# A change to a kernel

A Trainium2 kernel in raw Bass. Each change is traced through the code before it is run; then its result is given, and at the end why.

## The inputs

From the reference program:

~~~python
D_MODEL = 1024
BATCH = 1
SEQ = 512
DEPTH = 2
N_MIXERS = 2
N_POOL_LAYERS = (DEPTH + 1) // 2
N_SGU_LAYERS = DEPTH // 2
POOL_WINDOWS = (2, 4, 8, 16)
POOL_GROUPS = 4
POOL_WIDTH = D_MODEL
POOL_GROUP_DIM = POOL_WIDTH // POOL_GROUPS
SGU_CHUNK = 128
SGU_HEADS = 4
SGU_WIDTH = 2 * D_MODEL
SGU_HEAD_DIM = SGU_WIDTH // SGU_HEADS
N_EXPERTS = 64
TOP_K = 8
N_GROUPS = 8
TOPK_GROUPS = 4
EXPERT_DIM = D_MODEL // 4
SHARED_DIM = EXPERT_DIM
ROUTED_SCALE = 2.5
EXPERT_BLOCK = 128
DEEPNORM_ALPHA = (2 * DEPTH) ** 0.25
DEEPNORM_BETA = (8 * DEPTH) ** -0.25
LN_EPS = 1e-5
kernel_name = "hybrid_pool_sgu_moe_deepnorm"
_drawn_inputs = setup_inputs
def setup_inputs(seed: int = 0) -> dict:
    key = jax.random.key(seed)
    keys = iter(jax.random.split(key, 32))
    def nrm(shape, scale):
        return jax.random.normal(next(keys), shape, jnp.float32) * scale
    beta = DEEPNORM_BETA
    return {
        "x": nrm((BATCH, SEQ, D_MODEL), 1.0),
        "pool_w_in": nrm((N_POOL_LAYERS, D_MODEL, POOL_WIDTH), D_MODEL ** -0.5),
        "pool_w_grp": nrm((N_POOL_LAYERS, POOL_GROUPS, POOL_GROUP_DIM, POOL_GROUP_DIM), POOL_GROUP_DIM ** -0.5),
        "pool_scale": 1.0 + nrm((N_POOL_LAYERS, POOL_WIDTH), 0.1),
        "pool_w_out": nrm((N_POOL_LAYERS, POOL_WIDTH, D_MODEL), beta * POOL_WIDTH ** -0.5),
        "sgu_w_in": nrm((N_SGU_LAYERS, D_MODEL, 2 * SGU_WIDTH), D_MODEL ** -0.5),
        "sgu_b_in": nrm((N_SGU_LAYERS, 2 * SGU_WIDTH), 0.02),
        "sgu_ln_g": 1.0 + nrm((N_SGU_LAYERS, SGU_WIDTH), 0.1),
        "sgu_ln_b": nrm((N_SGU_LAYERS, SGU_WIDTH), 0.02),
        "sgu_w_s": nrm((N_SGU_LAYERS, SGU_HEADS, SGU_CHUNK, SGU_CHUNK), SGU_CHUNK ** -0.5),
        "sgu_b_s": 1.0 + nrm((N_SGU_LAYERS, SGU_HEADS, SGU_CHUNK), 0.1),
        "sgu_w_out": nrm((N_SGU_LAYERS, SGU_WIDTH, D_MODEL), beta * SGU_WIDTH ** -0.5),
        "ln_mix_g": 1.0 + nrm((DEPTH, D_MODEL), 0.1),
        "ln_mix_b": nrm((DEPTH, D_MODEL), 0.02),
        "moe_w_router": nrm((DEPTH, D_MODEL, N_EXPERTS), D_MODEL ** -0.5),
        "moe_router_bias": nrm((DEPTH, N_EXPERTS), 0.01),
        "moe_w_gate": nrm((DEPTH, N_EXPERTS, D_MODEL, EXPERT_DIM), D_MODEL ** -0.5),
        "moe_w_up": nrm((DEPTH, N_EXPERTS, D_MODEL, EXPERT_DIM), D_MODEL ** -0.5),
        "moe_w_down": nrm((DEPTH, N_EXPERTS, EXPERT_DIM, D_MODEL), beta * EXPERT_DIM ** -0.5),
        "moe_sh_gate": nrm((DEPTH, D_MODEL, SHARED_DIM), D_MODEL ** -0.5),
        "moe_sh_up": nrm((DEPTH, D_MODEL, SHARED_DIM), D_MODEL ** -0.5),
        "moe_sh_down": nrm((DEPTH, SHARED_DIM, D_MODEL), beta * SHARED_DIM ** -0.5),
        "ln_ffn_g": 1.0 + nrm((DEPTH, D_MODEL), 0.1),
        "ln_ffn_b": nrm((DEPTH, D_MODEL), 0.02),
    }
def setup_inputs(seed=0):
    import zlib
    import numpy as np
    out = dict(_drawn_inputs(seed))
    spreads = {}
    factors = {'sgu_b_in': 3.479, 'sgu_ln_b': 4.292}
    for name, (base, spread) in spreads.items():
        noise = np.random.default_rng([zlib.crc32(name.encode()), seed]).standard_normal(out[name].shape)
        drawn = base * np.exp(spread * noise) if base else spread * noise
        out[name] = __import__('jax').numpy.asarray(drawn.astype(out[name].dtype))
    for name, factor in factors.items():
        out[name] = (out[name] * factor).astype(out[name].dtype)
    return out
~~~

## The kernel

This version passes the check below. Parts that the changes do not touch are left out, as marked.

~~~python
from contextlib import ExitStack
import concourse.bass as bass
from concourse import mybir
ALU = mybir.AluOpType
ACT = mybir.ActivationFunctionType
AX = mybir.AxisListType
F32 = mybir.dt.float32
F32R = mybir.dt.float32r
U32 = mybir.dt.uint32
I32 = mybir.dt.int32
P = 128
BANK = 512
# ... lines 13 to 16 left out
ROWS = 4
WAYS = 4
LATE = 4096
COLS = 4
# ... lines 21 to 25 left out
def wait(eng, sem, value):
    if isinstance(value, int) and value <= 0:
        return
    eng.wait_ge(sem, value)
def hybrid_trunk(nc, x, pool_w_in, pool_w_grp, pool_scale, pool_w_out, sgu_w_in, sgu_b_in, sgu_ln_g, sgu_ln_b,
                 sgu_w_s, sgu_b_s, sgu_w_out, ln_mix_g, ln_mix_b, moe_w_router, moe_router_bias, moe_w_gate,
                 moe_w_up, moe_w_down, moe_sh_gate, moe_sh_up, moe_sh_down, ln_ffn_g, ln_ffn_b, out):
    _, S, D = x.shape
    DEPTH, E, _, F = moe_w_gate.shape
    T = S // P
    K = D // P
    J = F // P
    TOP = 8
    NG = 8
    EG = E // NG
    TOPG = 4
    SW = sgu_w_in.shape[2] // 2
    KS = SW // P
# ... lines 44 to 49 stand in the diff
    LAG = 4
    LAST_BODY = (E - AHEAD) // WAYS
    RAW = (3, 4, 5, 0, 1, 2)
# ... lines 53 to 57 left out
    for l in range(DEPTH):
# ... lines 59 to 64 left out
    split_units = [(l, m) for l in range(DEPTH) for m in range(RAW_UNITS[l]) if (l, m) != (0, GROUP_UNIT)]
# ... lines 66 to 68 left out
    with ExitStack() as ctx:
        def sb(name, shape, dt=F32):
            return ctx.enter_context(nc.sbuf_tensor(name, shape, dt))
        def sem(name):
            return ctx.enter_context(nc.semaphore(name))
        ps = [ctx.enter_context(nc.psum_tensor(f"ps{i}", [P, BANK], F32)) for i in range(8)]
# ... lines 75 to 80 left out
        x_tok = sb("x_tok", [P, T, D])
        xT_at = next_place()
        xT = sb("xT", [P, K, S])
        ident = sb("ident", [P, P])
        before = sb("before", [P, P])
        ones = sb("ones", [P, P])
# ... lines 87 to 89 left out
        wr = sb("wr", [P, DEPTH, K, E])
        rb = sb("rb", [P, DEPTH, E])
        scale_col = sb("scale_col", [P, K])
        sgu_cols = sb("sgu_cols", [P, 3, KS])
# ... lines 94 to 100 left out
        counts_i = sb("counts_i", [P, E], I32)
# ... lines 102 to 144 left out
        sh_sil, at = area(at, J, S)
        sh_hT, at = area(at, J, S)
# ... lines 147 to 150 left out
        scores, r_at = area(y_at, T, E)
# ... lines 152 to 162 left out
        chosen, r_at = area(r_at, T, E)
# ... lines 164 to 167 left out
        most, r_at = area(r_at, 1)
        assert r_at <= end_rows
        xT_high = alias("xT_high", xT_at, [P, K, S])
        xT_low = alias("xT_low", ring_at + 4 * UNIT * 6, [P, K, S])
        w_high = [alias(f"w_high{i}", ring_at + 4 * UNIT * (8 + 2 * i), [P, UNIT]) for i in range(2)]
        w_low = [alias(f"w_low{i}", ring_at + 4 * UNIT * (9 + 2 * i), [P, UNIT]) for i in range(2)]
        yT_high = alias("yT_high", work_at + 4 * yT_at, [P, K, S])
        yT_low = alias("yT_low", work_at + 4 * (yT_at + K * S), [P, K, S])
        gT_high = alias("gT_high", work_at + 4 * T * SW, [P, KS, S])
        gT_low = alias("gT_low", work_at, [P, T, SW])
        onehot = alias("onehot", work_at + 4 * onehot_at, [P, 2, T, CAP])
        table = alias("table", work_at + 4 * table_at, [P, T, E * COLS])
        hT_high = alias("hT_high", work_at + 4 * hT_at, [P, 2, J, CAP])
        hT_low = alias("hT_low", work_at + 4 * hT_low_at, [P, 2, J, CAP])
        down_high = alias("down_high", xT_at, [P, 2, UNIT])
        down_low = alias("down_low", ring_at, [P, RING, UNIT])
        landed = [sem(f"landed{i}") for i in range(RING)]
        consts = sem("consts")
# ... lines 186 to 192 stand in the diff
        out_stored = sem("out_stored")
        carrier = sem("carrier")
        high_ok, low_ok = sem("high_ok"), sem("low_ok")
        out_used = sem("out_used")
        z_ps, z_sb, pooled_ok, grp_ps, grp_hi, grp_sb = map(sem, ("z_ps", "z_sb", "pooled_ok", "grp_ps", "grp_hi", "grp_sb"))
        bias_in = [sem("bias_in0"), sem("bias_in1")]
        v_ps, v_add, v_sb, v_var, v_std, v_ok = map(sem, ("v_ps", "v_add", "v_sb", "v_var", "v_std", "v_ok"))
        ws_in, ws_cut, ws_ps, ws_ok, wsum_ps, wsum_ok = map(sem, ("ws_in", "ws_cut", "ws_ps", "ws_ok", "wsum_ps", "wsum_ok"))
        u_ps, u_sb, sp_ps, gated_ok = map(sem, ("u_ps", "u_sb", "sp_ps", "gated_ok"))
        names = ("mix_ps mix_res "
                 "x1_stored table_ok shg_ps sh_sil_ok sh_h_ok shy_ps base_ok "
                 "o_w o_onehot o_idx_ps o_idx o_gath o_gathered o_t o_xgt_a o_xgt_b o_h o_silu o_hok o_y o_ya o_yb o_scat o_scattered o_done").split()
        L = [{n: sem(f"{n}_{l}") for n in names} for l in range(DEPTH)]
        onehot_ok, idx_ps, idx_ok, t_ps, xgt_a, xgt_b, h_ps, silu_ok, h_ok, y_ps, ya, yb = map(
            sem, ("onehot_ok", "idx_ps", "idx_ok", "t_ps", "xgt_a", "xgt_b", "h_ps", "silu_ok", "h_ok", "y_ps", "ya", "yb"))
        h_step, down_high_ok, down_low_ok = map(sem, ("h_step", "down_high_ok", "down_low_ok"))
        gathered = [sem(f"gathered{i}") for i in range(WAYS)]
        scattered = [sem(f"scattered{i}") for i in range(WAYS)]
        rows_in = [sem(f"rows_in{i}") for i in range(ROWS)]
        logit_ps, score_ok, chosen_ok, pos_ps, slots_ok, zeroed = map(
            sem, ("logit_ps", "score_ok", "chosen_ok", "pos_ps", "slots_ok", "zeroed"))
        norm_var, norm_std, norm_done = map(sem, ("norm_var", "norm_std", "norm_done"))
        x_turned, xT_a, xT_b = map(sem, ("x_turned", "xT_a", "xT_b"))
        def expert_unit(l, i, r, k):
# ... lines 217 to 222 stand in the diff
            l, m = split_units[n]
            q = m - (RAW_UNITS[l] - OUT_UNITS[l])
# ... lines 225 to 247 left out
        def _(sp):
# ... lines 249 to 260 left out
            def wait_raw_used(l, m):
                if (l, m) == (0, GROUP_UNIT):
                    sp.wait_ge(grp_ps, K)
                else:
                    sp.wait_ge(low_ok, split_no[l, m] + 1)
            def last_raw(l, place):
                return max(m for m in range(RAW_UNITS[l]) if raw_at[l, m][0] == place)
            def load(l, i, r, k, w):
                place, _ = expert_unit(l, 0, r, k)
                src = w[l, bass.ds(count(i, r), 1)].rearrange("o (p c) f -> p (o c f)", p=P)
                sp.dma_start(ring[:, place, :], src).then_inc(landed[place], 16)
            def load_gate_up(l, i, r):
                wait(sp, h_ps, nth(l, i, r) - WAYS + 1)
                load(l, i, r, 0, moe_w_gate)
                load(l, i, r, 1, moe_w_up)
            def load_down(l, i, r):
                wait(sp, y_ps, nth(l, i, r) - WAYS + 1)
                load(l, i, r, 2, moe_w_down)
            def load_rows(l):
                wait_scattered(sp, l)
                sp.wait_ge(L[l]["o_done"], 1)
                picks = picked_dram[l].rearrange("(t p k) d -> t p (k d)", t=T, k=TOP)
                for n in range(T * TOP // 2):
                    g = l * T * TOP // 2 + n
                    wait(sp, rows_used, (g - ROWS + 1 if n >= ROWS else 0))
                    half = n % (TOP // 2)
                    sp.dma_start(rows[n % ROWS], picks[n // (TOP // 2), :, half * 2 * D:(half + 1) * 2 * D]
                                 ).then_inc(rows_in[n % ROWS], 16)
            EARLY = 3
            for l in range(DEPTH):
                s = L[l]
                for m, (kind, src) in enumerate(mixer_sources(l)):
# ... lines 293 to 297 left out
                    elif l > 0:
                        sp.wait_ge(y_ps if place % 3 == 2 else h_ps, l * E - (WAYS - 1 if place >= 3 else 0))
                    dst = ring[:, place, :].rearrange("p (c f) -> p c f", c=K if kind == "w" else 2)
# ... lines 301 to 307 stand in the diff
                                 w[l].rearrange("(p c) f -> p c f", p=P)).then_inc(landed[k], 16)
                for r in range(WAYS):
                    for k, w in enumerate((moe_w_gate, moe_w_up, moe_w_down)):
                        place = expert_unit(l, 0, r, k)[0]
# ... lines 312 to 318 stand in the diff
                            sp.wait_ge(s["mix_ps"], 2 * T)
                        load(l, 0, r, k, w)
                load_gate_up(l, 0, WAYS)
                with sp.Fori(1, E // WAYS - 1) as body:
# ... lines 323 to 330 left out
                sp.wait_ge(s["table_ok"], 2)
                n_most = sp.value_load(most_i[0:1, 0:1], min_val=0, max_val=S)
                with sp.If(n_most > CAP):
                    sp.wait_ge(y_ps, E * (l + 1))
                    with sp.Fori(0, E) as e:
                        n_e = sp.value_load(counts_i[0:1, bass.ds(e, 1)], min_val=0, max_val=S)
                        with sp.If(n_e > CAP):
                            for k, w in enumerate((moe_w_gate, moe_w_up, moe_w_down)):
                                src = w[l, bass.ds(e, 1)].rearrange("o (p c) f -> p (o c f)", p=P)
                                sp.dma_start(ring[:, k, :], src).then_inc(s["o_w"], 16)
                            sp.wait_ge(s["o_y"], e * (PASSES - 1) + (PASSES - 1))
                            sp.sem_inc(carrier, 1)
                        with sp.Else():
                            sp.sem_inc(s["o_w"], 48)
# ... lines 345 to 349 left out
            for t in range(T):
                sp.wait_ge(norm_done, (2 * DEPTH - 1) * T + t + 1)
                sp.dma_start(out[0, t * P:(t + 1) * P, :], x_tok[:, t, :]).then_inc(out_stored, 16)
            sp.wait_ge(out_stored, 16 * T)
        @block.gpsimd
        def _(pool):
            gp = nc.gpsimd
            gp.memset(ident[:, :], 0.0).then_inc(const_step, 1)
            gp.memset(before[:, :], 1.0).then_inc(const_step, 1)
            gp.memset(lower[:, :, :], 1.0).then_inc(const_step, 1)
            gp.memset(ones[:, :], 1.0).then_inc(consts, 1)
# ... lines 361 to 380 left out
            def load_gain_shift(q, g, b):
                pool.dma_start(gain_of(q)[:, 0, :], g.partition_broadcast(P)).then_inc(gain_in, 16)
                pool.dma_start(gain_of(q)[:, 1, :], b.partition_broadcast(P)).then_inc(gain_in, 16)
# ... lines 384 to 393 left out
            def gather(l, i, r):
# ... lines 395 to 398 left out
                def move(n):
                    pool.indirect_dma_start(
                        out=xg[0:n, b, :], out_offset=None, in_=x1_dram[l][:, :],
                        in_offset=bass.IndirectOffsetOnAxis(ap=token_idx[b][0:n, :], axis=0),
                        bounds_check=last_token, oob_is_err=False).then_inc(gathered[b], 16)
                by_size(l, i, r, move)
            def scatter(l, i, r):
# ... lines 406 to 409 left out
                def move(n):
                    pool.indirect_dma_start(
                        out=picked_dram[l][:, :],
                        out_offset=bass.IndirectOffsetOnAxis(ap=row_idx[b][0:n, :], axis=0),
                        in_=y_sb[0:n, b, :], in_offset=None,
                        bounds_check=last_row, oob_is_err=False).then_inc(scattered[b], 16)
                by_size(l, i, r, move)
# ... lines 417 to 422 stand in the diff
                    pool.dma_start(ws_raw, sgu_w_s[0].rearrange("h i j -> i h j")).then_inc(ws_in, 16)
                    pool.dma_start(bs_row.rearrange("p h i -> p (h i)"),
                                   sgu_b_s[0].rearrange("h i -> (h i)").partition_broadcast(P)).then_inc(ws_in, 16)
                    for u in range(8):
                        if u >= 2:
                            pool.wait_ge(v_add, T * (u - 1))
                        pool.dma_start(v_bias[:, u % 2, :], sgu_b_in[0, SW + u * 256:SW + (u + 1) * 256]
                                       .partition_broadcast(P)).then_inc(bias_in[u % 2], 16)
# ... lines 431 to 436 left out
                for t in range(T):
                    pool.wait_ge(norm_done, 2 * l * T + t + 1)
                    pool.dma_start(x1_dram[l][t * P:(t + 1) * P, :], x_tok[:, t, :]).then_inc(s["x1_stored"], 16)
# ... lines 440 to 445 left out
                pool.wait_ge(s["table_ok"], 2)
# ... lines 447 to 460 left out
                with pool.If(n_most > CAP):
                    wait_scattered(pool, l)
                    pool.reg_mov(passed, 0)
                    with pool.Fori(0, E) as e:
                        n_e = pool.value_load(counts_i[0:1, bass.ds(e, 1)], min_val=0, max_val=S)
                        with pool.If(n_e > CAP):
                            for p in range(PASSES - 1):
# ... lines 468 to 480 left out
                                pool.indirect_dma_start(
                                    out=picked_dram[l][:, :],
                                    out_offset=bass.IndirectOffsetOnAxis(ap=row_idx[0][0:CAP, :], axis=0),
# ... lines 484 to 495 left out
        def _(act):
            sc = nc.scalar
            chain = [0]
            def link(ins):
# ... lines 500 to 514 stand in the diff
                    act.wait_ge(x_turned, q * T + t + 1)
# ... lines 516 to 522 stand in the diff
                act.wait_ge(landed[place], there)
                if n >= 2:
                    wait_split_used(act, n - 2)
                sc.activation(w_high[n % 2][:, :], ring[:, place, :], ACT.Copy).then_inc(high_ok, 1)
            def norm(q):
                for t in range(T):
# ... lines 529 to 531 left out
                    sc.activation(std[:, t:t + 1], mv[:, t, 1:2], ACT.Sqrt, bias=eps[:, 0:1]).then_inc(norm_std, 1)
            def split_down_high(l, i, r):
# ... lines 534 to 537 left out
                sc.activation(down_high[:, r % 2, :], ring[:, place, :], ACT.Copy).then_inc(down_high_ok, 1)
            def silu(l, i, r):
# ... lines 540 to 542 left out
                sc.activation(sil[:, r % 2, :], ps[r % 2][:, 0:J * CAP], ACT.Silu).then_inc(silu_ok, 1)
            def xgt_half(l, i, r):
# ... lines 545 to 547 left out
                sc.activation(xgT[:, r % 2, 0:4, :], ps[4][:, 0:4 * CAP].rearrange("p (c n) -> p c n", c=4),
                              ACT.Copy).then_inc(xgt_a, 1)
            def y_half(l, i, r):
# ... lines 551 to 555 left out
                sc.activation(y_sb[0:CAP, b, 0:HALF], ps[2][0:CAP, :], ACT.Copy,
                              scale=slots[0:CAP, bass.ds(count(i, r) * 3 + 2, 1)]).then_inc(ya, 1)
            for l in range(DEPTH):
                s = L[l]
                if l == 0:
                    split_high(0)
# ... lines 562 to 567 stand in the diff
                                      scale=scale_col[:, jd:jd + 1]).then_inc(grp_hi, 1)
                    for j in range(K):
                        act.wait_ge(z_ps, j + 1)
                        if j == 0:
                            act.wait_ge(small, SMALL_ALL)
                        if j >= 2:
                            act.wait_ge(pooled_ok, j - 1)
                        sc.activation(z_pad[:, j % 2, 16:], ps[j % 4][:, :], ACT.Copy).then_inc(z_sb, 1)
# ... lines 576 to 584 left out
                else:
                    act.wait_ge(ws_ps, 1)
                    sc.activation(wsT[:, :, :], ps[6][:, :].rearrange("p (h n) -> p h n", h=HEADS), ACT.Copy).then_inc(ws_ok, 1)
                    act.wait_ge(wsum_ps, 1)
                    sc.activation(ws_sum[:, :, :], ps[7][:, :].rearrange("p (h n) -> p h n", h=HEADS), ACT.Copy).then_inc(wsum_ok, 1)
                    for u in range(8):
                        for t in range(T):
                            act.wait_ge(v_add, u * T + t + 1)
                            blk = v_tok[:, t, u * 256:(u + 1) * 256]
                            sc.activation(blk, blk, ACT.Gelu_apprx_tanh).then_inc(v_sb, 1)
                        split_high(SPLITS[0] + u + 2)
                    for j in range(KS):
                        if j == 1:
                            for t in range(T):
                                act.wait_ge(v_var, t + 1)
                                sc.activation(std[:, t:t + 1], mv[:, t, 1:2], ACT.Sqrt, bias=eps[:, 0:1]).then_inc(v_std, 1)
# ... lines 601 to 603 left out
                        sc.activation(gT[:, j, :], ps[4 + j % 2][:, :], ACT.Gelu_apprx_tanh,
                                      bias=sgu_cols[:, 0, j:j + 1]).then_inc(u_sb, 1)
                        if j % 2 == 1:
                            split_high(SPLITS[0] + 8 + j // 2 + 2)
                    for q in range(2, OUT_UNITS[1]):
                        split_high(SPLITS[0] + 16 + q)
# ... lines 610 to 620 stand in the diff
                        silu(l, 0, i + 1)
                    xgt_half(l, 0, i + 2)
# ... lines 623 to 639 left out
                with act.If(n_most > CAP):
                    with act.Fori(0, E) as e:
                        n_e = act.value_load(counts_i[0:1, bass.ds(e, 1)], min_val=0, max_val=S)
                        with act.If(n_e > CAP):
                            for p in range(PASSES - 1):
                                q = e * (PASSES - 1) + p
                                act.wait_ge(s["o_t"], q + 1)
                                sc.activation(xgT[:, 0, 0:4, :], ps[4][:, 0:4 * CAP].rearrange("p (c n) -> p c n", c=4),
                                              ACT.Copy).then_inc(s["o_xgt_a"], 1)
                                act.wait_ge(s["o_h"], q + 1)
                                sc.activation(sil[:, 0, :], ps[0][:, 0:J * CAP], ACT.Silu).then_inc(s["o_silu"], 1)
                                act.wait_ge(s["o_y"], q + 1)
                                act.sem_inc(carrier, 1)
                                sc.activation(y_sb[0:CAP, 0, 0:HALF], ps[2][0:CAP, :], ACT.Copy,
                                              scale=slots[0:CAP, bass.ds(e * 3 + 2, 1)]).then_inc(s["o_ya"], 1)
# ... lines 655 to 663 left out
                if l + 1 < DEPTH:
# ... lines 665 to 668 left out
        def _(dve):
            ve = nc.vector
            chain = [0]
            def link(ins):
                chain[0] += 1
                ins.then_inc(dve_step, 1)
# ... lines 675 to 681 stand in the diff
                        continue
                    dve.wait_ge(xT_a, q * T + t + 1)
                    for half in range(2):
                        at = (slice(None), slice(4 * half, 4 * half + 4), slice(t * P, (t + 1) * P))
                        m = ve.tensor_tensor(xT_low[at], banks[half], xT_high[at].bitcast(F32), ALU.subtract)
                    m.then_inc(xT_b, 1)
# ... lines 688 to 693 left out
            def norm_stats(q, t):
                for h in range(2):
                    link(ve.bn_stats(stats[:, t, h, :], x_tok[:, t, h * HALF:(h + 1) * HALF]))
                ve.bn_aggr(mv[:, t, :], stats[:, t, 0:2, :].rearrange("p a b -> p (a b)")).then_inc(norm_var, 1)
            def norm_apply(q, t):
# ... lines 699 to 705 left out
                ve.scalar_tensor_tensor(out=xt, in0=xt, scalar=rstd[:, t:t + 1], in1=gain_of(q)[:, 1, :],
                                        op0=ALU.mult, op1=ALU.add).then_inc(norm_done, 1)
# ... lines 708 to 721 left out
            def product(l, i, r):
# ... lines 723 to 727 left out
                ve.tensor_tensor(h, h, ps[r % 2][:, J * CAP:2 * J * CAP], ALU.mult).then_inc(h_step, 1)
# ... lines 729 to 743 left out
            def y_half(l, i, r):
# ... lines 745 to 749 left out
                ve.tensor_scalar(y_sb[0:CAP, b, HALF:D], ps[3][0:CAP, :], slots[0:CAP, bass.ds(e * 3 + 2, 1)], None,
                                 ALU.mult).then_inc(yb, 1)
            def route(l):
                s = L[l]
                dve.wait_ge(score_ok, l + 1)
# ... lines 755 to 784 left out
                columns = table[:, :, :].rearrange("p t (e k) -> p t e k", k=COLS)
                link(ve.tensor_tensor(scores, scores, grec.unsqueeze(2).to_broadcast([P, T, E]), ALU.mult))
                link(ve.tensor_copy(columns[:, :, :, 2], scores))
                ve.tensor_tensor(columns[:, :, :, 3], scores, columns[:, :, :, 2].bitcast(F32), ALU.subtract)
                m = ve.tensor_copy(columns[:, :, :, 0], tok_id[:, :].unsqueeze(2).to_broadcast([P, T, E]))
                m.then_inc(chosen_ok, 1)
                src, step = chosen, 1
                spare = [cum_a, cum_b]
                while step < E:
                    dst = spare[0]
                    ve.tensor_copy(dst[:, :, 0:step], src[:, :, 0:step])
                    link(ve.tensor_tensor(dst[:, :, step:], src[:, :, step:], src[:, :, 0:E - step], ALU.add))
                    src, step = dst, 2 * step
                    spare.reverse()
                dst = spare[0]
                link(ve.tensor_tensor(dst, src, chosen, ALU.subtract))
                link(ve.tensor_tensor(columns[:, :, :, 1], dst, tok_row[:, :].unsqueeze(2).to_broadcast([P, T, E]), ALU.add))
            def place_tokens(l):
# ... lines 803 to 814 stand in the diff
                m = ve.tensor_scalar(edge[:, g, :], edge[:, g, :], 1.0 / w, float(w), ALU.max, ALU.mult)
            link(m)
            for l in range(DEPTH):
# ... lines 818 to 820 left out
                turn(2 * l)
                if l == 0:
                    split_low(1)
                    def y_low(jd):
                        dve.wait_ge(grp_hi, jd + 1)
                        ve.scalar_tensor_tensor(out=yT_low[:, jd, :], in0=ps[4 + jd % 2][:, :],
                                                scalar=scale_col[:, jd:jd + 1], in1=yT_high[:, jd, :].bitcast(F32),
                                                op0=ALU.mult, op1=ALU.subtract).then_inc(grp_sb, 1)
                    for j in range(K):
# ... lines 830 to 833 left out
                        for n in range(g + 1):
                            step, b = 1 << n, spare[n % 2]
# ... lines 836 to 851 left out
                else:
# ... lines 853 to 865 left out
                    for t in range(T):
                        dve.wait_ge(v_std, t + 1)
                        link(ve.reciprocal(rstd[:, t:t + 1], std[:, t:t + 1]))
                        ve.tensor_scalar(v_tok[:, t, :], v_tok[:, t, :], mv[:, t, 0:1], rstd[:, t:t + 1],
                                         ALU.subtract, ALU.mult).then_inc(v_ok, 1)
                    split_low(SPLITS[0] + 11)
                    dve.wait_ge(wsum_ok, 1)
                    def gate(j):
# ... lines 874 to 878 left out
                        flat = ps[6 + j % 2][:, :]
# ... lines 880 to 897 left out
                for t in range(T):
                    for h in range(2):
                        dve.wait_ge(s["mix_ps"], 2 * t + h + 1)
                        xt = x_tok[:, t, h * HALF:(h + 1) * HALF]
                        m = ve.scalar_tensor_tensor(out=xt, in0=xt, scalar=ALPHA, in1=ps[2 * t + h][:, :],
                                                    op0=ALU.mult, op1=ALU.add)
                        m.then_inc(s["mix_res"], 1)
                    dve.wait_ge(s["mix_res"], 2 * t + 2)
                    norm_stats(2 * l, t)
                    if t > 0:
                        norm_apply(2 * l, t - 1)
# ... lines 909 to 918 stand in the diff
                    dve.wait_ge(s["x1_stored"], 16 * T)
                    for t in range(T):
                        for h in range(2):
                            dve.wait_ge(s["shy_ps"], 2 * t + h + 1)
                            xt = x_tok[:, t, h * HALF:(h + 1) * HALF]
                            m = ve.scalar_tensor_tensor(out=xt, in0=xt, scalar=ALPHA, in1=ps[2 * (t % 2) + h][:, :],
                                                        op0=ALU.mult, op1=ALU.add)
# ... lines 926 to 961 left out
                with dve.If(n_most > CAP):
                    wait_scattered(dve, l)
                    dve.wait_ge(ya, E * (l + 1))
                    with dve.Fori(0, E) as e:
                        n_e = dve.value_load(counts_i[0:1, bass.ds(e, 1)], min_val=0, max_val=S)
                        with dve.If(n_e > CAP):
                            for p in range(PASSES - 1):
# ... lines 969 to 984 left out
                                ve.tensor_tensor(hT[:, 0, :, :].rearrange("p j n -> p (j n)"), sil[:, 0, :],
                                                 ps[0][:, J * CAP:2 * J * CAP], ALU.mult).then_inc(s["o_hok"], 1)
                                dve.wait_ge(s["o_y"], q + 1)
                                dve.wait_ge(s["o_idx"], q + 1)
                                ve.tensor_scalar(y_sb[0:CAP, 0, HALF:D], ps[3][0:CAP, :],
                                                 slots[0:CAP, bass.ds(e * 3 + 2, 1)], None, ALU.mult).then_inc(s["o_yb"], 1)
# ... lines 991 to 1001 left out
                if l + 1 < DEPTH:
                    split_low(SPLITS[0])
                    split_low(SPLITS[0] + 1)
                dve.wait_ge(s["base_ok"], 2 * T)
                for t in range(T):
# ... lines 1007 to 1013 stand in the diff
                        dve.wait_ge(rows_used, g + 1)
                    norm_stats(2 * l + 1, t)
                    norm_apply(2 * l + 1, t)
# ... lines 1017 to 1041 stand in the diff
                return w_high[n % 2], w_low[n % 2]
            def product3(out, left, right, first, last):
                te.matmul(out, left[0], right[0], start=first, stop=False)
                te.matmul(out, left[0], right[1], start=False, stop=False)
                return te.matmul(out, left[1], right[0], start=False, stop=last)
            def by_column(halves, at):
                return [w[:, :].rearrange("p (c f) -> p c f", c=K)[:, at[0], at[1]] for w in halves]
            def x_part(c, tokens):
                return xT_high[:, c, tokens], xT_low[:, c, tokens]
# ... lines 1051 to 1072 left out
            def gate_up(l, i, r):
# ... lines 1074 to 1077 left out
                for k in range(2):
# ... lines 1079 to 1081 left out
                    for j in range(J):
                        for c in range(K):
                            m = te.matmul(ps[r % 2][:, (k * J + j) * CAP:(k * J + j + 1) * CAP],
                                          w[:, c, bass.ds(j, P, step=J)], xgT[:, r % 2, c, :],
                                          start=(c == 0), stop=(c == K - 1))
                m.then_inc(h_ps, 1)
            def down(l, i, r):
# ... lines 1089 to 1094 left out
                for h in range(2):
                    for j in range(J):
                        cols = slice(j * D + h * HALF, j * D + (h + 1) * HALF)
                        m = product3(ps[2 + h][0:CAP, :], (hT_high[:, r % 2, j, :], hT_low[:, r % 2, j, :]),
                                     (down_high[:, r % 2, cols], down_low[:, place, cols]), j == 0, j == J - 1)
                m.then_inc(y_ps, 1)
            pe.wait_ge(consts, 11)
# ... lines 1102 to 1108 stand in the diff
                        if g == 0:
                            pe.wait_ge(landed[place], there)
                        w = ring[:, place, :].rearrange("p (g k d) -> p g k d", g=4, k=2)
                        pe.wait_ge(pooled_ok, 2 * g + 2)
                        for jd in range(2):
                            if 2 * g + jd >= 2:
                                pe.wait_ge(grp_sb, 2 * g + jd - 1)
                            for k in range(2):
                                m = te.matmul(ps[4 + jd][:, :], w[:, g, k, jd * P:(jd + 1) * P], pooled[:, 2 * g + k, :],
# ... lines 1118 to 1187 left out
                for tiles in ((0, 1), (2, 3)):
                    for q, w in first_two:
# ... lines 1190 to 1196 left out
                        if tiles[0] == 2 and q < OUT_UNITS[l] - 2:
# ... lines 1198 to 1209 left out
                        m.then_inc(s["mix_ps"], 1)
                if l == 0:
# ... lines 1212 to 1244 stand in the diff
                            if n >= 4:
                                pe.wait_ge(s["base_ok"], n - 3)
                            for j in range(J):
                                m = te.matmul(ps[2 * (t % 2) + h][:, :], sh_hT[:, j, t * P:(t + 1) * P],
# ... lines 1249 to 1254 stand in the diff
                    if i >= -1:
                        gate_up(l, 0, i + 1)
# ... lines 1257 to 1340 left out
~~~

## The check

Each version is built for the chip and then run in the instruction-level simulator with its race detector on. The run must end, and the outputs must be finite and agree with the reference within bounds. A version can fail by a data race, a semaphore race, a deadlock, NaN or inf, wrong values, a read of memory that it has not written, or a refusal by the build. The simulator fills memory that was never written with NaN and refuses most reads of bytes that still belong to an earlier tile.

## Change 1, to the kernel above

~~~diff
--- before.py
+++ after.py
@@ -44,6 +44,7 @@
     HEADS = sgu_w_s.shape[1]
     ALPHA = (2 * DEPTH) ** 0.25
     HALF = D // 2
+    SH = S // 2
     PASSES = -(-S // CAP)
     assert D == 1024 and S == 512 and F == 256 and E == 64 and SW == 2048 and RING == 3 * WAYS
     UNIT = 2 * D
@@ -186,7 +187,6 @@
         const_step = sem("const_step")
         small = sem("small")
         rows_used = sem("rows_used")
-        x_in = sem("x_in")
         gain_in = sem("gain_in")
         dve_step = sem("dve_step")
         act_step = sem("act_step")
@@ -217,6 +217,8 @@
             u = 3 * (r + 1) + k
             place = u % RING
             return place, i * 4 + 16 * (moe_base[l][place] + u // RING + 1)
+        def turn_bank(q, t):
+            return 2 * (t % 2) if q % 2 == 0 else 0
         def gain_of(q):
             return gain_late if q == 2 else gain_shift
         def wait_split_used(eng, n):
@@ -301,7 +303,7 @@
                     sp.dma_start(dst, src).then_inc(landed[place], 16)
                     if l == 0 and m == 0:
                         for t in range(T):
-                            sp.dma_start(x_tok[:, t, :], x[0, t * P:(t + 1) * P, :]).then_inc(x_in, 16)
+                            sp.dma_start(x_tok[:, t, :], x[0, t * P:(t + 1) * P, :]).then_inc(rows_in[t], 16)
                 for k, w in enumerate((moe_sh_gate, moe_sh_up, moe_sh_down)):
                     wait_raw_used(l, last_raw(l, k))
                     sp.dma_start(ring[:, k, :].rearrange("p (c f) -> p c f", c=w.shape[1] // P),
@@ -312,7 +314,7 @@
                         if r == 0:
                             wait_raw_used(l, last_raw(l, place))
                         elif place < 3:
-                            sp.wait_ge(s["shy_ps"] if k == 2 else s["shg_ps"], 2 * T if k == 2 else k + 1)
+                            sp.wait_ge(s["shy_ps"] if k == 2 else s["shg_ps"], 2 * T if k == 2 else k + 3)
                         elif place < 8:
                             sp.wait_ge(z_ps if l == 0 else u_ps, K if l == 0 else KS)
                         else:
@@ -417,6 +419,7 @@
             for l in range(DEPTH):
                 s = L[l]
                 if l == 0:
+                    pool.wait_ge(x_turned, T)
                     load_gain_shift(0, ln_mix_g[0], ln_mix_b[0])
                 else:
                     pool.wait_ge(norm_done, (2 * l - 1) * T + T)
@@ -500,15 +503,6 @@
                 chain[0] += 1
                 ins.then_inc(act_step, 1)
                 act.wait_ge(act_step, chain[0])
-            with nc.allow_non_contiguous_dma(reason="per-channel columns, a few hundred numbers"):
-                act.dma_start(scale_col[:, :], pool_scale[0].rearrange("(k p) -> p k", p=P)).then_inc(small, 16)
-                act.dma_start(sgu_cols[:, 0, :], sgu_b_in[0, 0:SW].rearrange("(k p) -> p k", p=P)).then_inc(small, 16)
-                act.dma_start(sgu_cols[:, 1, :], sgu_ln_g[0].rearrange("(k p) -> p k", p=P)).then_inc(small, 16)
-                act.dma_start(sgu_cols[:, 2, :], sgu_ln_b[0].rearrange("(k p) -> p k", p=P)).then_inc(small, 16)
-            act.dma_start(rb[:, :, :].rearrange("p l e -> p (l e)"),
-                          moe_router_bias.rearrange("l e -> (l e)").partition_broadcast(P)).then_inc(small, 16)
-            for l in range(DEPTH):
-                act.dma_start(wr[:, l, :, :], moe_w_router[l].rearrange("(p c) e -> p c e", c=K)).then_inc(small, 16)
             SMALL_ALL = 16 * (5 + DEPTH)
             def turn(q):
                 for t in range(T):
@@ -516,7 +510,7 @@
                     for half in range(2 if q % 2 == 0 else 1):
                         dst = xT_high if q % 2 == 0 else xT
                         m = sc.activation(dst[:, 4 * half:4 * half + 4, t * P:(t + 1) * P],
-                                          ps[2 * (t % 2) + half][:, :].rearrange("p (c n) -> p c n", c=4), ACT.Copy)
+                                          ps[turn_bank(q, t) + half][:, :].rearrange("p (c n) -> p c n", c=4), ACT.Copy)
                     m.then_inc(xT_a, 1)
             def split_high(n):
                 place, there = raw_at[split_units[n]]
@@ -562,6 +556,15 @@
                 turn(2 * l)
                 if l == 0:
                     split_high(1)
+                    with nc.allow_non_contiguous_dma(reason="per-channel columns, a few hundred numbers"):
+                        act.dma_start(scale_col[:, :], pool_scale[0].rearrange("(k p) -> p k", p=P)).then_inc(small, 16)
+                        act.dma_start(sgu_cols[:, 0, :], sgu_b_in[0, 0:SW].rearrange("(k p) -> p k", p=P)).then_inc(small, 16)
+                        act.dma_start(sgu_cols[:, 1, :], sgu_ln_g[0].rearrange("(k p) -> p k", p=P)).then_inc(small, 16)
+                        act.dma_start(sgu_cols[:, 2, :], sgu_ln_b[0].rearrange("(k p) -> p k", p=P)).then_inc(small, 16)
+                    act.dma_start(rb[:, :, :].rearrange("p l e -> p (l e)"),
+                                  moe_router_bias.rearrange("l e -> (l e)").partition_broadcast(P)).then_inc(small, 16)
+                    for layer in range(DEPTH):
+                        act.dma_start(wr[:, layer, :, :], moe_w_router[layer].rearrange("(p c) e -> p c e", c=K)).then_inc(small, 16)
                     def y_high(jd):
                         act.wait_ge(grp_ps, jd + 1)
                         sc.activation(yT_high[:, jd, :], ps[4 + jd % 2][:, :], ACT.Copy,
@@ -610,11 +613,13 @@
                 norm(2 * l)
                 turn(2 * l + 1)
                 act.wait_ge(logit_ps, (l + 1) * T)
-                sc.activation(scores.rearrange("p t e -> p (t e)"), ps[6][:, 0:T * E], ACT.Sigmoid).then_inc(score_ok, 1)
-                act.wait_ge(s["shg_ps"], 1)
-                for j in range(J):
-                    sc.activation(sh_sil[:, j, :], ps[j][:, :], ACT.Silu).then_inc(s["sh_sil_ok"], 1)
-                act.wait_ge(s["shg_ps"], 2)
+                sc.activation(scores.rearrange("p t e -> p (t e)"), ps[2][:, 0:T * E], ACT.Sigmoid).then_inc(score_ok, 1)
+                for half in range(2):
+                    act.wait_ge(s["shg_ps"], 2 * half + 1)
+                    sc.activation(sh_sil[:, :, half * SH:(half + 1) * SH],
+                                  ps[4 + 2 * half][:, :].rearrange("p (j n) -> p j n", j=J), ACT.Silu
+                                  ).then_inc(s["sh_sil_ok"], 1)
+                act.wait_ge(s["shg_ps"], 4)
                 for i in range(-2, WAYS):
                     if i >= -1:
                         split_down_high(l, 0, i + 1)
@@ -675,7 +680,7 @@
                 dve.wait_ge(dve_step, chain[0])
             def turn(q):
                 for t in range(T):
-                    banks = [ps[2 * (t % 2) + half][:, :].rearrange("p (c n) -> p c n", c=4) for half in range(2)]
+                    banks = [ps[turn_bank(q, t) + half][:, :].rearrange("p (c n) -> p c n", c=4) for half in range(2)]
                     dve.wait_ge(x_turned, q * T + t + 1)
                     if q % 2:
                         ve.tensor_copy(xT[:, 4:8, t * P:(t + 1) * P], banks[1]).then_inc(xT_b, 1)
@@ -803,12 +808,12 @@
                 s = L[l]
                 dve.wait_ge(pos_ps, l + 1)
                 flat = posm.rearrange("p t e -> p (t e)")
-                link(ve.scalar_tensor_tensor(out=flat, in0=ps[6][:, 0:T * E], scalar=1.0,
+                link(ve.scalar_tensor_tensor(out=flat, in0=ps[3][:, 0:T * E], scalar=1.0,
                                              in1=chosen.rearrange("p t e -> p (t e)"), op0=ALU.add, op1=ALU.mult))
                 link(ve.tensor_scalar(flat, flat, -1.0, None, ALU.add))
-                link(ve.reduce_max(most, ps[6][:, T * E:(T + 1) * E], axis=AX.X))
+                link(ve.reduce_max(most, ps[3][:, T * E:(T + 1) * E], axis=AX.X))
                 ve.tensor_copy(most_i[:, :], most).then_inc(s["table_ok"], 1)
-                ve.tensor_copy(counts_i[:, :], ps[6][:, T * E:(T + 1) * E]).then_inc(s["table_ok"], 1)
+                ve.tensor_copy(counts_i[:, :], ps[3][:, T * E:(T + 1) * E]).then_inc(s["table_ok"], 1)
             dve.wait_ge(consts, 11)
             link(ve.reciprocal(edge, edge))
             for g, w in enumerate(WINDOWS):
@@ -909,10 +914,13 @@
                 norm_apply(2 * l, T - 1)
                 turn(2 * l + 1)
                 route(l)
-                for j in range(J):
-                    dve.wait_ge(s["shg_ps"], 2)
-                    dve.wait_ge(s["sh_sil_ok"], j + 1)
-                    ve.tensor_tensor(sh_hT[:, j, :], sh_sil[:, j, :], ps[2 + j][:, :], ALU.mult).then_inc(s["sh_h_ok"], 1)
+                for half in range(2):
+                    dve.wait_ge(s["shg_ps"], 2 * half + 2)
+                    dve.wait_ge(s["sh_sil_ok"], half + 1)
+                    tokens = slice(half * SH, (half + 1) * SH)
+                    ve.tensor_tensor(sh_hT[:, :, tokens], sh_sil[:, :, tokens],
+                                     ps[5 + 2 * half][:, :].rearrange("p (j n) -> p j n", j=J), ALU.mult
+                                     ).then_inc(s["sh_h_ok"], 1)
                 place_tokens(l)
                 dve.wait_ge(slots_ok, l + 1)
                 def add_shared():
@@ -1007,7 +1015,7 @@
                     for k in range(TOP // 2):
                         n = t * (TOP // 2) + k
                         g = l * T * (TOP // 2) + n
-                        dve.wait_ge(rows_in[n % ROWS], 16 * (g // ROWS + 1))
+                        dve.wait_ge(rows_in[n % ROWS], 16 * (g // ROWS + 2))
                         link(ve.tensor_tensor(x_tok[:, t, :], x_tok[:, t, :], rows[n % ROWS][:, 0:D], ALU.add))
                         ve.tensor_tensor(x_tok[:, t, :], x_tok[:, t, :], rows[n % ROWS][:, D:2 * D], ALU.add
                                          ).then_inc(rows_used, 1)
@@ -1017,25 +1025,26 @@
         @block.tensor
         def _(pe):
             te = nc.tensor
-            def turn(q, turned=None):
-                for t in range(T):
+            def turn(q, tiles=range(T), turned=None):
+                apart = 2 if q % 2 == 0 else 1
+                for t in tiles:
                     if q > 0:
                         pe.wait_ge(norm_done, (q - 1) * T + t + 1)
-                    if t >= 2:
-                        pe.wait_ge(xT_a, q * T + t - 1)
-                        pe.wait_ge(xT_b, q * T + t - 1)
+                    else:
+                        pe.wait_ge(rows_in[t], 16)
+                    if t >= apart:
+                        pe.wait_ge(xT_a, q * T + t - apart + 1)
+                        pe.wait_ge(xT_b, q * T + t - apart + 1)
                     for c in range(K):
-                        m = te.transpose(ps[2 * (t % 2) + c // 4][:, (c % 4) * P:(c % 4 + 1) * P],
+                        m = te.transpose(ps[turn_bank(q, t) + c // 4][:, (c % 4) * P:(c % 4 + 1) * P],
                                          x_tok[:, t, bass.ds(c, P, step=K)], ident[:, :])
                     m.then_inc(x_turned, 1)
-                    if turned and t > 0:
-                        pe.wait_ge(xT_a, q * T + t)
-                        pe.wait_ge(xT_b, q * T + t)
+                    if turned and t > tiles[0]:
                         turned(t - 1)
-                pe.wait_ge(xT_a, q * T + T)
-                pe.wait_ge(xT_b, q * T + T)
+                pe.wait_ge(xT_a, q * T + tiles[-1] + 1)
+                pe.wait_ge(xT_b, q * T + tiles[-1] + 1)
                 if turned:
-                    turned(T - 1)
+                    turned(tiles[-1])
             def split_unit(l, m):
                 n = split_no[l, m]
                 pe.wait_ge(low_ok, n + 1)
@@ -1102,7 +1111,6 @@
             for l in range(DEPTH):
                 s = L[l]
                 if l == 0:
-                    pe.wait_ge(x_in, 16 * T)
                     turn(0)
                     def group_product(g):
                         place, there = raw_at[0, GROUP_UNIT]
@@ -1212,33 +1220,36 @@
                     pe.wait_ge(small, 16 * (5 + DEPTH))
                 def router(t):
                     if t == 0:
-                        pe.wait_ge(s["mix_res"], 2 * T)
+                        pe.wait_ge(s["mix_res"], 3)
                     for c in range(K):
-                        m = te.matmul(ps[6][:, t * E:(t + 1) * E], xT[:, c, t * P:(t + 1) * P], wr[:, l, c, :],
+                        m = te.matmul(ps[2][:, t * E:(t + 1) * E], xT[:, c, t * P:(t + 1) * P], wr[:, l, c, :],
                                       start=(c == 0), stop=(c == K - 1))
                     m.then_inc(logit_ps, 1)
-                turn(2 * l + 1, router)
-                pe.wait_ge(s["mix_res"], 2 * T)
-                for k in range(2):
+                def shared_gate_up(half, k):
+                    pe.wait_ge(s["mix_res"], 6 + 2 * half)
                     w = gate_up_view(shared_unit(l, k))
                     for j in range(J):
                         for c in range(K):
-                            m = te.matmul(ps[2 * k + j][:, :], w[:, c, bass.ds(j, P, step=J)], xT[:, c, :],
-                                          start=(c == 0), stop=(c == K - 1))
+                            m = te.matmul(ps[4 + 2 * half + k][:, j * SH:(j + 1) * SH], w[:, c, bass.ds(j, P, step=J)],
+                                          xT[:, c, half * SH:(half + 1) * SH], start=(c == 0), stop=(c == K - 1))
                     m.then_inc(s["shg_ps"], 1)
+                turn(2 * l + 1, range(T // 2), router)
+                shared_gate_up(0, 0)
+                turn(2 * l + 1, range(T // 2, T), router)
+                shared_gate_up(0, 1)
+                shared_gate_up(1, 0)
+                shared_gate_up(1, 1)
                 pe.wait_ge(score_ok, l + 1)
                 pe.wait_ge(chosen_ok, l + 1)
                 for t in range(T):
                     for b in range(t + 1):
-                        te.matmul(ps[6][:, t * E:(t + 1) * E], before[:, :] if b == t else ones[:, :], chosen[:, b, :],
+                        te.matmul(ps[3][:, t * E:(t + 1) * E], before[:, :] if b == t else ones[:, :], chosen[:, b, :],
                                   start=(b == 0), stop=(b == t))
                 for b in range(T):
-                    m = te.matmul(ps[6][:, T * E:(T + 1) * E], ones[:, :], chosen[:, b, :], start=(b == 0), stop=(b == T - 1))
+                    m = te.matmul(ps[3][:, T * E:(T + 1) * E], ones[:, :], chosen[:, b, :], start=(b == 0), stop=(b == T - 1))
                 m.then_inc(pos_ps, 1)
-                pe.wait_ge(s["table_ok"], 2)
                 def shared_down():
                     w = down_view(shared_unit(l, 2))
-                    pe.wait_ge(s["sh_h_ok"], J)
                     for t in range(T):
                         for h in range(2):
                             n = 2 * t + h
@@ -1249,6 +1260,8 @@
                                               w[:, j, h * HALF:(h + 1) * HALF], start=(j == 0), stop=(j == J - 1))
                             m.then_inc(s["shy_ps"], 1)
                     pe.wait_ge(s["base_ok"], 2 * T)
+                pe.wait_ge(s["sh_h_ok"], 2)
+                pe.wait_ge(s["table_ok"], 2)
                 for i in range(-AHEAD, WAYS):
                     if i == -2:
                         shared_down()
~~~

### Trace

1. Hunks in order:
   - `SH = S // 2` (256) is added.
   - `x_in` is removed, and `turn_bank` is added (even q: 0 or 2; odd q: 0).
   - x loads now increment `rows_in[t]`.
   - The SP wait on `shg_ps` becomes `k + 3`.
   - Pool waits `x_turned >= T` before the first gain load.
   - Seven ACT DMAs on `small` move after `split_high(1)`.
   - ACT and DVE `turn` take banks from `turn_bank`.
   - Sigmoid reads ps[2]; silu runs by token half from ps[4] and ps[6].
   - `place_tokens` reads ps[3]; the shared product reads ps[5] and ps[7].
   - The DVE row wait becomes `g // ROWS + 2`.
   - PE `turn` is rewritten with `tiles` and `apart`; the `x_in` wait goes.
   - Router, shared gate/up and positions change banks and order; the `sh_h_ok` and `table_ok` waits move to just before the expert loop.

2. Do the x loads still order every x_tok reader? SP issues `x_tok[:, t, :]` with `rows_in[t]` +16, and PE executes `pe.wait_ge(rows_in[t], 16)` for t = 0..3 when q is 0. `x_tok` is [P, T, D] with T = 4 and ROWS = 4, so each index has one load. The first DVE use shown is the residual update behind `mix_ps`, which PE increments after all four waits. The order closes through PE.

3. Can a gathered-row DMA satisfy a wait meant for x, or the reverse? In `load_rows`, n=0 of layer 0 adds 16 to `rows_in[0]`, and DVE needs 16*(0//4+2) = 32. At g=5 the index is 1 and the wait is 48: x, g=1, g=5. At g=31 the index is 3 and the wait is 16*(7+2) = 144: x plus eight loads. `load_rows` first waits for `o_done` and the scatters, which come long after PE's turn(0). SP also waits `rows_used >= g - 3` before reusing a buffer. Each wait therefore has one possible set of increments. Of the waits for gathered rows only the DVE wait is printed, and it was shifted.

4. Moved ACT DMAs: four column loads, one rb load and DEPTH = 2 wr loads give 7 × 16 = 112 = `SMALL_ALL`. ACT waits for this at j == 0, before any scale use. `y_low` on DVE waits `grp_hi`, which ACT increments after that wait. PE has `pe.wait_ge(small, 16 * (5 + DEPTH))` before the router reads `wr`. DVE uses the bias after `score_ok`, later still on ACT. The loop variable is named `layer`, so `l` is not overwritten.

5. Could the new Pool wait form a cycle? PE's turn(0) needs `consts`, rows_in and ACT/DVE evacuation. Pool's constants stand before its layer loop, and the gain is needed only in normalisation after the mixer. x_turned reaches 4 without Pool's gain load. No cycle appears in the printed lines.

6. PE `turn`, even q: `apart` is 2. At t=2 it waits xT_a and xT_b >= q*4+1, so tile 0's banks 0 and 1 are free; at t=3, q*4+2 frees banks 2 and 3. This matches the old waits. The end waits for q*4+4.

7. PE `turn`, q=1: every tile uses banks 0 and 1.
   - t=0 waits norm_done >= 1, which follows mix_res 2, so both banks have been read.
   - t=1 waits xT_a and xT_b >= 5, then transposes and calls router(0). Those same waits prove tile 0 is in xT.
   - The end of the first call waits 6 and calls router(1).
   - The second call's t=2 waits 6 again, t=3 waits 7 then router(2), and the end waits 8 then router(3).

   ACT reads `ps[0]`, DVE `banks[1]`, which is ps[1]. The removed inner wait is thus replaced by the `apart` wait.

8. Is bank 2 free for the router? Tile 1 of the mixer residual uses banks 2 and 3, and DVE's third `mix_res` increment follows the read of bank 2. `pe.wait_ge(s["mix_res"], 3)` matches. The four groups use columns 0..255 in sequence. Each new start clears bits over the bank but leaves the data of closed groups, as the Trainium skill's PSUM page states. Sigmoid waits `logit_ps >= (l+1)*4`.

9. Shared gate/up: half 0 uses banks 4 and 5, freed by mix_res 5 and 6; the wait is 6. Half 1 uses banks 6 and 7 with a wait of 8. Each bank holds j=0 in columns 0..255 and j=1 in 256..511: 512 fp32, exactly one bank. The j=0 group closes before j=1 starts. Half 0 reads xT tokens 0..255, covered by the end waits of the first turn call; later turns write tokens 256..511. Half 1 follows the second turn call.

10. `shg_ps` counts (0,0)=1, (0,1)=2, (1,0)=3, (1,1)=4. ACT waits 1 and 3 for banks 4 and 6; DVE waits 2 and 4 for banks 5 and 7, plus `sh_sil_ok` 1 and 2. SP reloads the gate unit after 3 and the up unit after 4, each being its last reader. ACT's wait for 4 precedes `split_down_high`, whose `down_high` overlays xT; the last xT read has then finished.

11. Could the earlier first `shg_ps` let ACT overwrite `sh_sil`'s work area too soon? ACT first passes all of turn and `logit_ps` for four tiles, which PE increments after the whole mixer. So the silu starts no earlier than the mixer's end.

12. Positions: PE waits `chosen_ok`, issued on DVE after all mix_res updates, so bank 3 is free. Five groups of 64 columns use 320 of 512. `place_tokens` waits `pos_ps`, and every ps[3] read is ordered before PE's `table_ok >= 2`: the mask read is linked ahead of both counted copies, and the reduction is linked ahead of them too.

13. Before the expert loop, `sh_h_ok >= 2` proves DVE finished banks 5 and 7, and through `sh_sil_ok` that ACT finished 4 and 6. Shared down writes banks 0..3: 0 and 1 closed by xT_a/xT_b, 2 by `score_ok`, 3 by `table_ok`. Deadlock check: DVE runs route, product, then place_tokens; PE issues all shared gate/up matmuls and positions before waiting `sh_h_ok`. ACT's sigmoid precedes its silu, so score_ok does not depend on DVE's product. The graph is acyclic.

14. Operand check: the silu maps [P, 2, 256] PSUM onto `sh_sil[:, :, 256-wide slice]`, and the product has one SBUF and one PSUM tensor input with the same shape. Both are fp32, and no Pool instruction touches PSUM.

15. No fault remains in the printed lines. The riskiest access is the expert loop's reuse of banks 4..6 after the split halves; `pe.wait_ge(s["sh_h_ok"], 2)` closes it. Hidden lines are the residual risk. The forecast is a pass.

Verdict before the run: it passes the check (chance of passing: 90 in 100).

### Result

The version passed the check.

## Why change 1 passed

A near version deadlocked:

~~~text
DeadlockException: Deadlock detected!
simulate(): machine quiescent with 34 timeline(s) still parked — deadlock:
  core 0 I-109: parked on SemWait { wait: SyncWait { sync_type: semaphore, id: 152, ant_name: Some("shg_ps_0"), wait_mode: sem_ge_imm, wait_value: Some(3), wait_reg: None }, receive_overhead_ns: 0 }
  core 0 I-2556: parked on SemWait { wait: SyncWait { sync_type: semaphore, id: 235, ant_name: Some("norm_var"), wait_mode: sem_ge_imm, wait_value: Some(9), wait_reg: None }, receive_overhead_ns: 8 }
[cut]
~~~

From that version to this one:

~~~diff
--- before.py
+++ after.py
@@ -564,6 +564,6 @@
                     act.dma_start(rb[:, :, :].rearrange("p l e -> p (l e)"),
                                   moe_router_bias.rearrange("l e -> (l e)").partition_broadcast(P)).then_inc(small, 16)
-                    for l in range(DEPTH):
-                        act.dma_start(wr[:, l, :, :], moe_w_router[l].rearrange("(p c) e -> p c e", c=K)).then_inc(small, 16)
+                    for layer in range(DEPTH):
+                        act.dma_start(wr[:, layer, :, :], moe_w_router[layer].rearrange("(p c) e -> p c e", c=K)).then_inc(small, 16)
                     def y_high(jd):
                         act.wait_ge(grp_ps, jd + 1)
~~~

The easiest place to break was the name of the small loop moved into ACT's layer loop. Moved under `if l == 0:`, it runs inside `for l in range(DEPTH)`, whose body later evaluates `norm(2 * l)`, `turn(2 * l + 1)` and the waits with `l + 1`. The old block also said `for l in range(DEPTH)`, but stood before the layer loop, which set `l` again. `for layer in range(DEPTH)` leaves `l` at 0.

The near version reused `l`. The deciding rule is Python's: a for loop leaves its variable at the last value, here 1, while `s` stays `L[0]`. ACT then built `norm(2)` in layer 0. Its first wait is likely `norm_var` >= 2*4 + 0 + 1 = 9 (the wait line is left out), which the message prints for I-2556. DVE's layer 0 mixer norm gives at most 4 increments by then. Without ACT's `norm_std`, the normalised rows that PE's `turn(1)` awaits through `norm_done` likely never come, so no shared matmul is issued. SP, likely I-109, stays at `shg_ps_0` >= 3, its `k + 3` with k = 0.

In the passing version the rename is the only difference, so `norm(0)` is built and the counts meet.

On a chip. No chip run of this version is shown, and a pass in the simulator leaves that open.

The trace in hindsight. The forecast was right. Step 4 decided it: "The loop variable is named `layer`, so `l` is not overwritten." Step 15 ranked the reuse of banks 4..6 as the riskiest place, while the near run broke at the loop name.

Step 3 is false where it says "SP also waits `rows_used >= g - 3` before reusing a buffer": the code gives `g - ROWS + 1 if n >= ROWS else 0`, so for g = 16..19 (layer 1, n = 0..3) there is no such wait, and `o_done` of layer 1 stands before them instead.

Steps 4, 5 and 11 lean partly on left-out lines. The pass settles, in the simulator only, the doubts on bank reuse, the Pool wait and the row counts.

To carry over. When a block with its own loop is moved into another loop of the same Python function, check whether its loop variable rebinds a name that the rest of the enclosing body still uses for waits and indices.
